# A change to a kernel

A Trainium2 kernel in Tile for eight cores. Each change is traced through the code before it is run; then its result is given, and at the end why.

## The reference

~~~python
import math
import jax, jax.numpy as jnp
from jax import lax
import numpy as np
D_MODEL = 1024
BATCH = 1
SEQ = 2048
DEPTH = 1
EXPAND = 2
D_INNER = EXPAND * D_MODEL
D_SB = D_INNER // 2
D_SSD = D_INNER - D_SB
SB_HEAD_DIM = 64
SB_HEADS = D_SB // SB_HEAD_DIM
SB_BLOCK = 128
SSD_HEAD_DIM = 64
SSD_HEADS = D_SSD // SSD_HEAD_DIM
SSD_GROUPS = 2
SSD_STATE = 128
SSD_CHUNK = 128
CONV_W = 4
CONV_DIM = D_SSD + 2 * SSD_GROUPS * SSD_STATE
D_IN_PROJ = 4 * D_SB + D_SSD + CONV_DIM + SSD_HEADS
EPS = 1e-6
kernel_name = "hymba_stickbreaking_ssd_layer"
def rmsnorm(x, w):
    xf = x.astype(jnp.float32)
    y = xf * lax.rsqrt(jnp.mean(xf * xf, axis=-1, keepdims=True) + EPS)
    return (y * w.astype(jnp.float32)).astype(x.dtype)
def causal_depthwise_conv(u, w, b):
    l = u.shape[1]
    up = jnp.pad(u, ((0, 0), (CONV_W - 1, 0), (0, 0)))
    out = b
    for i in range(CONV_W):
        out = out + up[:, i:i + l] * w[i]
    return out
def stick_breaking_attention(q, k, v):
    b, l, h, d = q.shape
    nb = l // SB_BLOCK
    scale = 1.0 / math.sqrt(d)
    qb = q.astype(jnp.float32).reshape(b, nb, SB_BLOCK, h, d).transpose(1, 0, 2, 3, 4)
    kf = k.astype(jnp.float32)
    vf = v.astype(jnp.float32)
    key_pos = jnp.arange(l)
    def block(args):
        qi, i = args
        z = jnp.einsum('bqhd,bkhd->bhqk', qi, kf) * scale
        q_pos = i * SB_BLOCK + jnp.arange(SB_BLOCK)
        mask = key_pos[None, :] < q_pos[:, None]
        log_keep = jnp.where(mask, jax.nn.log_sigmoid(-z), 0.0)
        rest = lax.cumsum(log_keep, axis=3, reverse=True) - log_keep
        w = jnp.where(mask, jnp.exp(jax.nn.log_sigmoid(z) + rest), 0.0)
        return jnp.einsum('bhqk,bkhd->bqhd', w, vf)
    o = lax.map(block, (qb, jnp.arange(nb)))
    return o.transpose(1, 0, 2, 3, 4).reshape(b, l, h, d)
def ssd_chunked(xh, dt, a, Bm, Cm):
    b, l, h, p = xh.shape
    g, n = Bm.shape[2], Bm.shape[3]
    hpg = h // g
    c = l // SSD_CHUNK
    Q = SSD_CHUNK
    x = (xh.astype(jnp.float32) * dt[..., None]).reshape(b, c, Q, g, hpg, p)
    dA = (dt * a).reshape(b, c, Q, g, hpg).transpose(0, 1, 3, 4, 2)
    Bc = Bm.astype(jnp.float32).reshape(b, c, Q, g, n)
    Cc = Cm.astype(jnp.float32).reshape(b, c, Q, g, n)
    a_cs = jnp.cumsum(dA, axis=-1)
    seg = a_cs[..., :, None] - a_cs[..., None, :]
    tri = jnp.tril(jnp.ones((Q, Q), dtype=bool))
    Lmat = jnp.exp(jnp.where(tri, seg, -jnp.inf))
    cb = jnp.einsum('bctgn,bcsgn->bcgts', Cc, Bc)
    wts = cb[:, :, :, None] * Lmat
    y_diag = jnp.einsum('bcgkts,bcsgkp->bctgkp', wts, x)
    decay_to_end = jnp.exp(a_cs[..., -1:] - a_cs)
    states = jnp.einsum('bcsgn,bcgks,bcsgkp->bcgkpn', Bc, decay_to_end, x)
    chunk_decay = jnp.exp(a_cs[..., -1])
    def step(carry, inp):
        st, dec = inp
        return carry * dec[..., None, None] + st, carry
    init = jnp.zeros((b, g, hpg, p, n), jnp.float32)
    _, states_in = lax.scan(step, init, (jnp.moveaxis(states, 1, 0), jnp.moveaxis(chunk_decay, 1, 0)))
    states_in = jnp.moveaxis(states_in, 0, 1)
    y_off = jnp.einsum('bctgn,bcgkpn,bcgkt->bctgkp', Cc, states_in, jnp.exp(a_cs))
    return (y_diag + y_off).reshape(b, l, h, p)
def hybrid_layer(x, norm_w, w_in, q_norm_w, k_norm_w, conv_w, conv_b, dt_bias,
                 A_log, D_skip, sb_norm_w, ssd_norm_w, w_out):
    b, l, _ = x.shape
    hn = rmsnorm(x, norm_w)
    proj = hn @ w_in
    i1 = D_SB; i2 = 2 * D_SB; i3 = 3 * D_SB; i4 = 4 * D_SB
    i5 = i4 + D_SSD; i6 = i5 + CONV_DIM
    q, k, v, z_sb, z_ssd, xBC, dt_raw = jnp.split(proj, [i1, i2, i3, i4, i5, i6], axis=-1)
    q = rmsnorm(q.reshape(b, l, SB_HEADS, SB_HEAD_DIM), q_norm_w)
    k = rmsnorm(k.reshape(b, l, SB_HEADS, SB_HEAD_DIM), k_norm_w)
    v = v.reshape(b, l, SB_HEADS, SB_HEAD_DIM)
    o_sb = stick_breaking_attention(q, k, v).reshape(b, l, D_SB).astype(x.dtype)
    y_sb = rmsnorm(o_sb * jax.nn.silu(z_sb), sb_norm_w)
    xBC = jax.nn.silu(causal_depthwise_conv(xBC, conv_w, conv_b))
    xs, Bm, Cm = jnp.split(xBC, [D_SSD, D_SSD + SSD_GROUPS * SSD_STATE], axis=-1)
    xs = xs.reshape(b, l, SSD_HEADS, SSD_HEAD_DIM)
    dt = jax.nn.softplus(dt_raw.astype(jnp.float32) + dt_bias.astype(jnp.float32))
    a = -jnp.exp(A_log.astype(jnp.float32))
    y = ssd_chunked(xs, dt, a,
                    Bm.reshape(b, l, SSD_GROUPS, SSD_STATE),
                    Cm.reshape(b, l, SSD_GROUPS, SSD_STATE))
    y = y + D_skip.astype(jnp.float32)[:, None] * xs.astype(jnp.float32)
    y = y.reshape(b, l, D_SSD).astype(x.dtype)
    y_ssd = rmsnorm(y * jax.nn.silu(z_ssd), ssd_norm_w)
    mixed = jnp.concatenate([y_sb, y_ssd], axis=-1)
    return x + mixed @ w_out
def setup_float32(seed: int = 0) -> dict:
    key = jax.random.key(0)
    ks = jax.random.split(key, 14)
    f32 = jnp.float32
    x = jax.random.normal(ks[0], (BATCH, SEQ, D_MODEL), f32)
    norm_w = 1.0 + 0.02 * jax.random.normal(ks[1], (DEPTH, D_MODEL), f32)
    w_in = jax.random.normal(ks[2], (DEPTH, D_MODEL, D_IN_PROJ), f32) * D_MODEL ** -0.5
    q_norm_w = 1.0 + 0.02 * jax.random.normal(ks[3], (DEPTH, SB_HEAD_DIM), f32)
    k_norm_w = 1.0 + 0.02 * jax.random.normal(ks[4], (DEPTH, SB_HEAD_DIM), f32)
    conv_w = jax.random.normal(ks[5], (DEPTH, CONV_W, CONV_DIM), f32) * CONV_W ** -0.5
    conv_b = 0.01 * jax.random.normal(ks[6], (DEPTH, CONV_DIM), f32)
    u = jax.random.uniform(ks[7], (DEPTH, SSD_HEADS), f32)
    dt0 = jnp.exp(u * (math.log(0.1) - math.log(0.001)) + math.log(0.001))
    dt_bias = dt0 + jnp.log(-jnp.expm1(-dt0))
    A_log = jnp.log(jax.random.uniform(ks[8], (DEPTH, SSD_HEADS), f32, minval=1.0, maxval=16.0))
    D_skip = 1.0 + 0.02 * jax.random.normal(ks[9], (DEPTH, SSD_HEADS), f32)
    sb_norm_w = 1.0 + 0.02 * jax.random.normal(ks[10], (DEPTH, D_SB), f32)
    ssd_norm_w = 1.0 + 0.02 * jax.random.normal(ks[11], (DEPTH, D_SSD), f32)
    w_out = jax.random.normal(ks[12], (DEPTH, D_INNER, D_MODEL), f32) * D_INNER ** -0.5
    return {"x": x, "norm_w": norm_w, "w_in": w_in, "q_norm_w": q_norm_w,
            "k_norm_w": k_norm_w, "conv_w": conv_w, "conv_b": conv_b,
            "dt_bias": dt_bias, "A_log": A_log, "D_skip": D_skip,
            "sb_norm_w": sb_norm_w, "ssd_norm_w": ssd_norm_w, "w_out": w_out}
def reference_float32(x, norm_w, w_in, q_norm_w, k_norm_w, conv_w, conv_b, dt_bias,
              A_log, D_skip, sb_norm_w, ssd_norm_w, w_out):
    for layer in range(DEPTH):
        x = hybrid_layer(x, norm_w[layer], w_in[layer], q_norm_w[layer], k_norm_w[layer],
                         conv_w[layer], conv_b[layer], dt_bias[layer], A_log[layer],
                         D_skip[layer], sb_norm_w[layer], ssd_norm_w[layer], w_out[layer])
    return x
_drawn_inputs = setup_float32
def setup_float32(seed=0):
    import zlib
    import numpy as np
    out = dict(_drawn_inputs(seed))
    spreads = {}
    factors = {'q_norm_w': 8.0,
     'k_norm_w': 8.0,
     'conv_b': 7.279,
     'D_skip': 7.032,
     'sb_norm_w': 5.843,
     'ssd_norm_w': 5.686}
    for name, (base, spread) in spreads.items():
        noise = np.random.default_rng([zlib.crc32(name.encode()), seed]).standard_normal(out[name].shape)
        drawn = base * np.exp(spread * noise) if base else spread * noise
        out[name] = __import__('jax').numpy.asarray(drawn.astype(out[name].dtype))
    for name, factor in factors.items():
        out[name] = (out[name] * factor).astype(out[name].dtype)
    return out
def setup_inputs():
    return {k: jnp.asarray(v).astype(jnp.bfloat16) for k, v in setup_float32(0).items()}
def reference(**inputs):
    out = reference_float32(**{k: v.astype(jnp.float32) for k, v in inputs.items()})
    return jax.tree.map(lambda v: v.astype(jnp.bfloat16), out)
~~~

## The kernel

This version passes the check below. Parts that the changes do not touch are left out, as marked.

~~~python
from concourse import bass, mybir
F32 = mybir.dt.float32
BF = mybir.dt.bfloat16
AF = mybir.ActivationFunctionType
ALU = mybir.AluOpType
AX = mybir.AxisListType
EPS = 1e-6
NEG = -29952.0
def input_shard_spec():
    return {}
def hi16(ap):
    names = " ".join("abcd"[i] for i in range(len(ap.shape) - 2))
    v = ap.bitcast(BF)
    return v.rearrange(f"p {names} (f two) -> p {names} f two", two=2)[..., 1]
def kernel(tc, ins, outs):
    nc = tc.nc
    x, w_in, w_out, out = ins["x"], ins["w_in"], ins["w_out"], outs[0]
    PS = bass.MemoryType.PSUM
    groups = [list(range(8))]
    pid = nc.sync.partition_id()
    pid_act = nc.scalar.partition_id()
    NoSync = mybir.DependencyInfo(mybir.DependencyClass.NoSync, mybir.DependencyReason.DATA)
    def after(inst, prev):
        tc.add_manual_dep(inst.ins, prev.ins.name, NoSync, reason="engine order")
# ... lines 25 to 28 left out
    with es, nc.allow_non_contiguous_dma(reason="small parameter loads"):
        cst = es.enter_context(tc.tile_pool(name="cst", bufs=1))
        per = es.enter_context(tc.tile_pool(name="per", bufs=1))
        ps = es.enter_context(tc.tile_pool(name="ps", bufs=1, space=PS))
        spp = es.enter_context(tc.tile_pool(name="spp", bufs=1))
        lat = spp
        def k2(name, shape, dt=F32):
            return spp.tile(shape, dt, name=name, tag="k2", bufs=7)
        def mmt(name, dt=F32, tag="mm", bufs=2):
            return ps.tile([128, 512 if dt == F32 else 1024], dt, name=name, tag=tag, bufs=bufs)
        st = per.tile([128, 2, 2, 1024], BF, name="st", tag="st", bufs=1)
# ... lines 40 to 42 left out
        ident = cst.tile([128, 128], BF, name="ident")
        nc.gpsimd.memset(ident[:], 0.0)
        nc.gpsimd.affine_select(out=ident[:], in_=ident[:], compare_op=ALU.not_equal, fill=1.0, base=0, pattern=[[-1, 128]], channel_multiplier=1)
        mhalf = cst.tile([128, 8], F32, name="mhalf")
        nc.vector.memset(mhalf[:], -0.5)
        nw = cst.tile([128, 8], BF, name="nw")
        nc.sync.dma_start(out=nw[:], in_=ins["norm_w"][0, :].rearrange("(k p) -> p k", p=128))
        W1 = per.tile([128, 8, 386], BF, name="W1", tag="W1", bufs=1)
        W2 = per.tile([128, 8, 256], BF, name="W2", tag="W2", bufs=1)
        W3 = per.tile([128, 8, 192], BF, name="W3", tag="W3", bufs=1)
        grp4 = pid // 4 * 4
        def wload(dst, off):
            n = dst.shape[2]
            return nc.sync.dma_start(out=dst, in_=w_in[0, :, bass.ds(off, n)].rearrange("(k p) c -> p k c", p=128))
# ... lines 57 to 59 left out
        qkw = cst.tile([128, 2], BF, name="qkw")
        hp = cst.tile([128, 3, 2], BF, name="hp")
        cw = cst.tile([128, 2, 5], BF, name="cw")
        onw = cst.tile([128, 16], BF, name="onw")
        def rsq(dst, src, scale, n):
            nc.gpsimd.tensor_scalar(out=dst, in0=src, scalar1=scale, scalar2=EPS, op0=ALU.mult, op1=ALU.add)
            nc.gpsimd.tensor_tensor(out=dst, in0=dst, in1=mhalf[:, 0:n], op=ALU.pow)
        def late_loads(behind):
            ld = []
            for h in range(2):
                ld.append(nc.sync.dma_start(out=qkw[h * 64:h * 64 + 64, 0:1], in_=ins["q_norm_w"][0, :].rearrange("(p o) -> p o", o=1)))
                ld.append(nc.sync.dma_start(out=qkw[h * 64:h * 64 + 64, 1:2], in_=ins["k_norm_w"][0, :].rearrange("(p o) -> p o", o=1)))
            for i, nm in enumerate(("dt_bias", "A_log", "D_skip")):
                ld.append(nc.sync.dma_start(out=hp[:, i, :], in_=ins[nm][0:1, bass.ds(pid * 2, 2)].to_broadcast([128, 2])))
            ld.append(wload(W3[:, :, 0:128], pid * 128 + 5120))
            ld.append(wload(W3[:, :, 128:160], pid * 32 + 6144))
            ld.append(wload(W3[:, :, 160:192], pid * 32 + 6400))
            for i, rows, off in ((0, slice(0, 128), pid * 128), (1, slice(0, 32), pid * 32 + 1024), (1, slice(32, 64), pid * 32 + 1280)):
                n = rows.stop - rows.start
                ld.append(nc.sync.dma_start(out=cw[rows, i, 0:4], in_=ins["conv_w"][0, :, bass.ds(off, n)].rearrange("w p -> p w")))
                ld.append(nc.sync.dma_start(out=cw[rows, i, 4:5], in_=ins["conv_b"][0, bass.ds(off, n)].rearrange("(p o) -> p o", o=1)))
            for s in range(2):
                ld.append(wload(W2[:, :, s * 128:(s + 1) * 128], pid * 128 + (3 + s) * 1024))
            ld.append(nc.sync.dma_start(out=onw[:, 0:8], in_=ins["sb_norm_w"][0, :].rearrange("(k p) -> p k", p=128)))
            ld.append(nc.sync.dma_start(out=onw[:, 8:16], in_=ins["ssd_norm_w"][0, :].rearrange("(k p) -> p k", p=128)))
            for i in ld:
                tc.add_manual_dep(i.ins, behind.ins.name, mybir.DependencyInfo(mybir.DependencyClass.Sync, mybir.DependencyReason.DATA), reason="behind the all-gather")
        hT = [per.tile([128, 8, 8, 128], BF, name=f"hT{p}", tag="big", bufs=2) for p in range(2)]
        hown = [st[:, 1, p, :].rearrange("p (k t) -> p k t", k=8) for p in range(2)]
        for p in range(2):
            ssx = cst.tile([128, 1], F32, name=f"ssx{p}")
            hn = k2("hn", [128, 1024], BF)
            nc.scalar.activation(hn[:], xo[:, p, :], AF.Square, accum_out=ssx[:])
            rx = cst.tile([128, 1], F32, name=f"rx{p}")
            rsq(rx[:], ssx[:], 1.0 / 1024, 1)
            nc.vector.tensor_scalar(out=hn[:], in0=xo[:, p, :], scalar1=rx[:], scalar2=None, op0=ALU.mult)
            tpp = mmt("tpx", BF)
            for k in range(8):
                nc.tensor.transpose(tpp[:, k * 128:(k + 1) * 128], hn[:, k * 128:(k + 1) * 128], ident[:])
            hw = nc.vector.tensor_tensor(out=hown[p], in0=tpp[:].rearrange("p (k t) -> p k t", k=8),
                                         in1=nw[:].unsqueeze(2).to_broadcast([128, 8, 128]), op=ALU.mult)
# ... lines 101 to 104 left out
        def h_tile(T, k):
            return hT[T // 8][:, T % 8, k, :]
        late_loads(hw)
        ones = cst.tile([128, 128], BF, name="ones")
        nc.vector.memset(ones[:], 1.0)
        nones = cst.tile([128, 128], BF, name="nones")
        nc.vector.memset(nones[:], -1.0)
        ntri = cst.tile([128, 128], BF, name="ntri")
        nc.gpsimd.affine_select(out=ntri[:], in_=nones[:], compare_op=ALU.is_gt, fill=0.0, base=0, pattern=[[-1, 128]], channel_multiplier=1)
        zero = cst.tile([128, 128], BF, name="zero")
        nc.vector.memset(zero[:], 0.0)
        sbmask = cst.tile([128, 128], BF, name="sbmask")
        nc.gpsimd.affine_select(out=sbmask[:], in_=zero[:], compare_op=ALU.is_gt, fill=NEG, base=0, pattern=[[1, 128]], channel_multiplier=-1)
        sdmask = cst.tile([128, 128], BF, name="sdmask")
        nc.gpsimd.affine_select(out=sdmask[:], in_=zero[:], compare_op=ALU.is_ge, fill=NEG, base=0, pattern=[[1, 128]], channel_multiplier=-1)
        onesf = cst.tile([128, 128], F32, name="onesf")
        nc.vector.memset(onesf[:], 1.0)
        triuf = cst.tile([128, 128], F32, name="triuf")
        nc.gpsimd.affine_select(out=triuf[:], in_=onesf[:], compare_op=ALU.is_ge, fill=0.0, base=0, pattern=[[1, 128]], channel_multiplier=-1)
        triu = cst.tile([128, 128], BF, name="triu")
        nc.vector.tensor_copy(triu[:], triuf[:])
        qz = [per.tile([128, 2048], BF, name=f"qz{h}") for h in range(2)]
        for h in range(2):
            nc.vector.memset(qz[h][64 - 64 * h:128 - 64 * h, :], 0.0)
        kT = per.tile([128, 2048], BF, name="kT")
        v = per.tile([128, 16, 128], BF, name="v")
        dtr = per.tile([128, 16, 2], F32, name="dtr")
        wqk = cst.tile([128, 1], F32, name="wqk")
        nc.vector.tensor_scalar(out=wqk[:], in0=qkw[:, 0:1], scalar1=qkw[:, 1:2], scalar2=0.125, op0=ALU.mult, op1=ALU.mult)
        def proj_qkv(T):
# ... lines 135 to 144 left out
            ss = cst.tile([128, 4], F32, name="ssq", tag="ssq", bufs=4)
            red = nc.vector.tensor_reduce(ss[:], sq, axis=AX.X, op=ALU.add)
            rq = cst.tile([128, 4], F32, name="rq", tag="rq", bufs=4)
            rsq(rq[:], ss[:], 1.0 / 64, 4)
            def scaled(nxt=None):
                qn = spp.tile([128, 4, 64], BF, name="qn", tag="qn", bufs=4)
                i = nc.vector.tensor_tensor(out=qn[:], in0=raw, in1=rq[:].unsqueeze(2).to_broadcast([128, 4, 64]), op=ALU.mult)
                if nxt is not None:
                    after(i, nxt)
                return qn
            return scaled, red
        def turn_qk(T, qn):
            tq = mmt("tq", BF, tag="tp", bufs=1)
            qf = qn[:].rearrange("p a b -> p (a b)")
            nc.tensor.transpose(tq[:, 0:128], qf[:, 0:128], ident[:])
            nc.tensor.transpose(tq[:, 128:256], qf[:, 128:256], ident[:])
            sl = slice(T * 128, T * 128 + 128)
            for h in range(2):
                hs = slice(64 * h, 64 * h + 64)
                nc.vector.tensor_scalar(out=qz[h][hs, sl], in0=tq[hs, 0:128], scalar1=wqk[hs, :], scalar2=None, op0=ALU.mult)
            nc.scalar.copy(kT[:, sl], tq[:, 128:256])
        xbc_t = per.tile([128, 3, 2048], BF, name="xbc", tag="xbc", bufs=1)
        xbc = [xbc_t[:, i, :] for i in range(3)]
        cwf = cst.tile([128, 2, 5], F32, name="cwf")
# ... lines 169 to 171 left out
        U = {}
        NCH = (128, 64)
        conv_out = [xbc[0], None]
        def proj_xbc(i, q4):
            n = NCH[i]
            if q4 == 0:
                dgs[i] = spp.tile([128, 4, 128], BF, name="dg", tag="dg", bufs=2)
                for t in range(4):
                    nc.vector.tensor_scalar(out=dgs[i][0:n, t, 0:n], in0=ident[0:n, 0:n], scalar1=cwf[0:n, i, t:t + 1], scalar2=None, op0=ALU.mult)
                if i == 1:
                    bc = per.tile([128, 2048], BF, name="bc", tag="e3", bufs=1)
# ... lines 183 to 186 left out
            u = spp.tile([128, 516], BF, name="U", tag="U", bufs=3)
# ... lines 188 to 193 left out
        def conv(i, q4):
            n = NCH[i]
            cv = mmt("cv")
            for t in range(4):
                nc.tensor.matmul(cv[0:n, :], lhsT=dgs[i][0:n, t, 0:n], rhs=U[i, q4][0:n, t:t + 512], start=(t == 0), stop=(t == 3))
            co = conv_out[i][:, 512 * q4:512 * q4 + 512]
            if i:
                nc.scalar.activation(co, cv[0:n, :], AF.Identity, bias=cwf[0:n, i, 4:5])
            else:
                nc.vector.tensor_scalar(out=co, in0=cv[0:n, :], scalar1=cwf[0:n, i, 4:5], scalar2=None, op0=ALU.add)
            if (i, q4) == (1, 3):
                share_bc()
        bcd = nc.dram_tensor("bc_all", [512, 2048], BF)
        def share_bc():
            with tc.collective(replica_groups=groups, stream=next(stream), shared_outs=[bcd[:, :]], sems=1) as cc:
                (rs,) = cc.sems
                inc = cc.remote_dma_broadcast_einops(bcd[:, :], conv_out[1], remote_sem=rs, repeat="R p f -> S (R p) f")
                cc.wait_inc(rs, inc, acquire=[bcd[:, :]])
            bv = bcd[:, :].rearrange("(r k p) f -> r k p f", k=2, p=32)
            for k in range(2):
                for r in range(4):
                    nc.sync.dma_start(out=xbc[1 + k][32 * r:32 * r + 32, :], in_=bv[bass.ds(grp4 + r, 1), k, :, :].rearrange("o p f -> (o p) f"))
        zh = per.tile([128, 16, 256], BF, name="zh", tag="st", bufs=1)
        def proj_z(T):
            acc = mmt("pz")
            for k in range(8):
                nc.tensor.matmul(acc[:, 0:256], lhsT=h_tile(T, k), rhs=W2[:, k, :], start=(k == 0), stop=(k == 7))
            (nc.scalar.copy if T >= 8 else nc.vector.tensor_copy)(zh[:, T, :], acc[:, 0:256])
        Et = {}
        def alloc_e(Q):
            if Q == 3:
                e3 = per.tile([128, 6, 2048], BF, name="e3", tag="e3", bufs=1)
            for J in range(Q + 1):
                for h in range(2):
                    if J == Q:
                        Et[Q, J, h] = per.tile([128, 1280], BF, name=f"E{Q}{J}{h}", tag="Ed", bufs=4)[:]
                    elif Q == 3:
                        Et[Q, J, h] = e3[:, 2 * J + h, :]
                    else:
                        Et[Q, J, h] = per.tile([128, 2048], BF, name=f"E{Q}{J}{h}", tag="Eo", bufs=4)[:]
        DOFF = [0, 512, 896, 1152]
        def evw(Q, J, h, b):
            if J == Q:
                return Et[Q, J, h][:, DOFF[b]:DOFF[b] + 512 - 128 * b], 128 * b
            return Et[Q, J, h][:, 512 * b:512 * b + 512], 0
        G = {}
        Yd = {}
        class Step:
            def __init__(self, u, Q, j1, h):
                self.u, self.Q, self.j1, self.h = u, Q, j1, h
                self.diag = j1 >= 4 * Q
                self.offs = [max(0, 128 * (j - 4 * Q)) for j in (j1, j1 - 1)]
            def first(self):
                S = spp.tile([128, 1024], F32, name="S", tag="S", bufs=4)
# ... lines 248 to 270 left out
                elif self.j1 > 1:
                    Y = k2("Y", [128, 512])
                    nc.gpsimd.tensor_tensor(out=Y[:], in0=self.S[0], in1=self.S[1], op=ALU.add)
                    self.out = Y[:]
            def grow(self, Y, S):
                n = S.shape[1]
                Y2 = k2("Y", [128, 512])
                nc.gpsimd.tensor_copy(Y2[:, 0:128], S[:, 0:128])
                nc.gpsimd.tensor_tensor(out=Y2[:, 128:n], in0=Y, in1=S[:, 128:n], op=ALU.add)
                return Y2[:, 0:n]
            def second(self):
                for a in range(2):
                    z, S, Y = self.z[a], self.S[a], self.Y[a]
                    n = S.shape[1]
                    nc.tensor.matmul(z[:, 0:n], lhsT=ntri[:], rhs=hi16(S), start=False, stop=True, skip_group_check=True)
                    if Y is not None:
                        nc.tensor.matmul(z[:, n - Y.shape[1]:n], lhsT=nones[:], rhs=hi16(Y), start=False, stop=True, skip_group_check=True)
                    j = self.j1 - a
                    nc.vector.tensor_tensor(out=evw(self.Q, j // 4, self.h, j % 4)[0], in0=z[:, 0:n], in1=S, op=ALU.subtract)
        def carry(Q, J, Ys):
            cs = mmt("cs", tag="cs", bufs=1)
            for h in range(2):
                for i in range(4):
                    nc.tensor.matmul(cs[:, h * 4 + i:h * 4 + i + 1], lhsT=hi16(Ys[h][:, i * 128:(i + 1) * 128]), rhs=ones[:, 0:1], start=True, stop=True)
            if J == 2 * Q:
                G[Q] = cst.tile([128, 6, 8], F32, name=f"R{Q}")
                nc.vector.tensor_copy(G[Q][:, J - 1, :], cs[:, 0:8])
            else:
                nc.vector.tensor_tensor(out=G[Q][:, J - 1, :], in0=cs[:, 0:8], in1=G[Q][:, J, :], op=ALU.add)
        def gates(Q):
            z4 = zh[:, 4 * Q:4 * Q + 4, :]
            nc.scalar.activation(z4, z4, AF.Silu)
        def silu_xbc(i, hf):
            xb = xbc[i][:, 1024 * hf:1024 * hf + 1024]
            nc.scalar.activation(xb, xb, AF.Silu)
        grecv = [[lat.tile([128, 8, 2, 64], BF, name=f"gr{i}{p}") for p in range(2)] for i in range(2)]
        def exchange(i, Q, gsend):
            dst = grecv[i][Q // 2][:, :, Q % 2, :]
            with tc.collective(replica_groups=groups, stream=next(stream), shared_outs=[dst], sems=1) as cc:
                (rs,) = cc.sems
                inc = cc.remote_dma_broadcast_einops(dst, gsend[:], remote_sem=rs, rearrange="R p S f -> S p R f")
                cc.wait_inc(rs, inc, acquire=[dst])
        def send4(i, g, Q):
            tp = mmt("tg", BF, tag="tp", bufs=1)
            for a in range(4):
                nc.tensor.transpose(tp[:, a * 128:(a + 1) * 128], g[:, a, :], ident[:])
            gsend = lat.tile([128, 8, 64], BF, name="gs", tag="gs", bufs=2)
            nc.vector.tensor_copy(gsend[:].rearrange("p a b -> p (a b)"), tp[:, 0:512])
            exchange(i, Q, gsend)
        oacc, Gq = {}, {}
        def exp_g(Q):
            if Q > 0:
                Gq[Q] = cst.tile([128, 6, 2, 4], F32, name=f"G{Q}")
                nc.scalar.activation(Gq[Q][:, 0:2 * Q].rearrange("p a b c -> p (a b c)"), G[Q][:, 0:2 * Q, :].rearrange("p a b -> p (a b)"), AF.Exp, scale=-1.0)
        def exp_e(Q, J, h):
            E = Et[Q, J, h]
            nc.scalar.activation(E, E, AF.Exp)
        def pv(Q, J, half):
# ... lines 329 to 337 left out
            if J == Q:
                oacc[Q] = lat.tile([128, 4, 2, 64], F32, name="oacc", tag="oacc", bufs=2)
# ... lines 340 to 346 left out
        def pv_list(Q):
            r = [(0.9, lambda: pv(Q, Q, (0, 1, 2, 3)))]
            for J in range(Q - 1, -1, -1):
                for half in ((2, 3), (0, 1)):
                    r.append((0.6, lambda J=J, half=half: pv(Q, J, half)))
            return r
        def attn_end(Q):
            g = lat.tile([128, 4, 128], BF, name="gsb", tag="gb", bufs=1)
            nc.vector.tensor_tensor(out=g[:], in0=oacc[Q][:].rearrange("p i h d -> p i (h d)"), in1=zh[:, 4 * Q:4 * Q + 4, 0:128], op=ALU.mult)
            return lambda: send4(0, g, Q)
        dts = per.tile([128, 32], F32, name="dts")
        ab = cst.tile([128, 2], F32, name="ab")
        dtb = dts[:].rearrange("p (a b) -> p a b", b=2)
        dA = lat.tile([128, 16, 2], F32, name="dA")
        dAh = lat.tile([128, 32], BF, name="dAh")
        dAl = lat.tile([128, 32], BF, name="dAl")
        acs = lat.tile([128, 32], F32, name="acs")
        ea = lat.tile([128, 16, 2], F32, name="ea")
        de = lat.tile([128, 16, 2], F32, name="de")
        dec = lat.tile([128, 16, 2], F32, name="dec")
        diagD = cst.tile([128, 128], BF, name="diagD")
        state = lat.tile([128, 128], F32, name="state")
        fl = lambda t: t[:].rearrange("p a b -> p (a b)")
        nab = cst.tile([128, 2], F32, name="nab")
        def ssd_da():
            nc.vector.tensor_tensor(out=dA[:], in0=dtb, in1=nab[:].unsqueeze(1).to_broadcast([128, 16, 2]), op=ALU.mult)
            nc.vector.tensor_copy(dAh[:], fl(dA))
            nc.vector.tensor_tensor(out=dAl[:], in0=fl(dA), in1=dAh[:], op=ALU.subtract)
        def ssd_setup():
# ... lines 376 to 380 left out
            dd = lat.tile([128, 32], F32, name="dd")
# ... lines 382 to 390 left out
        La = [per.tile([128, 4, 2, 2, 128], BF, name=f"L{i}", tag=f"W{1 + 2 * i}", bufs=1) for i in range(0)]
        def ssd_seg(p2):
            c2 = 2 * p2
            if p2 % 4 == 0:
                La.append(per.tile([128, 4, 2, 2, 128], BF, name=f"L{p2 // 4}", tag=("W1", "L1")[p2 // 4], bufs=1))
# ... lines 396 to 405 left out
        def ssd_exp(p2):
            L, seg = Lt[p2]
            nc.scalar.activation(L.rearrange("p c h t -> p (c h t)"), seg[:].rearrange("p a t -> p (a t)"), AF.Exp)
        def ssd_a(p2):
# ... lines 410 to 413 left out
            wt = lat.tile([128, 2, 2, 128], BF, name="wt", tag="wt", bufs=3)
            cbs = lat.tile([128, 2, 128], BF, name="cbs", tag="cbs", bufs=1)
# ... lines 416 to 424 left out
            xdt = lat.tile([128, 4, 64], BF, name="xdt", tag="xdt", bufs=3)
            nc.vector.tensor_tensor(out=xdt[:], in0=tp[:, 0:256].rearrange("p (h d) -> p h d", d=64), in1=dt2, op=ALU.mult)
            bt = lat.tile([128, 256], BF, name="bt", tag="bt", bufs=2)
            nc.scalar.copy(bt[:], tp[:, 256:512])
            xde = lat.tile([128, 4, 64], BF, name="xde", tag="xde", bufs=2)
# ... lines 430 to 433 left out
        def ssd_s(p2):
# ... lines 435 to 439 left out
            for a in range(2):
                c = 2 * p2 + a
                stb = lat.tile([128, 128], BF, name="stb", tag="stb", bufs=6)
# ... lines 443 to 448 left out
        def ssd_b(p2):
            wt, xdt, bt, xde = wts[p2]
            yy = mmt("yy")
            yd, yo = yy[:, 0:256], yy[:, 256:512]
            for a in range(2):
                c = 2 * p2 + a
                cs = slice(c * 128, c * 128 + 128)
                y = yd[:, a * 128:a * 128 + 128]
                nc.tensor.matmul(y, lhsT=xbc[0][:, cs], rhs=diagD[:], start=True, stop=True)
                for h in range(2):
                    nc.tensor.matmul(y[:, 64 * h:64 * h + 64], lhsT=wt[:, a, h, :], rhs=xdt[:, 2 * a + h, :], start=False, stop=True, skip_group_check=True)
                nc.tensor.matmul(yo[:, a * 128:a * 128 + 128], lhsT=xbc[2][:, cs], rhs=stbs[c][:], start=True, stop=True)
            c2 = 2 * p2
            y1 = k2("y1", [128, 4, 64])
            y1f = y1[:].rearrange("p a d -> p (a d)")
            nc.vector.tensor_tensor(out=y1[:], in0=yo.rearrange("p (a d) -> p a d", d=64), in1=ea[:, c2:c2 + 2, :].rearrange("p a b -> p (a b)").unsqueeze(2).to_broadcast([128, 4, 64]), op=ALU.mult)
            nc.vector.tensor_tensor(out=y1f, in0=yd, in1=y1f, op=ALU.add)
            Q, half = divmod(p2, 2)
            if half == 0:
                gss[Q] = lat.tile([128, 4, 128], BF, name="gssd", tag="g", bufs=2)
            g = gss[Q][:, 2 * half:2 * half + 2, :]
            nc.gpsimd.tensor_tensor(out=g, in0=y1f.rearrange("p (a b) -> p a b", a=2), in1=zh[:, c2:c2 + 2, 128:256], op=ALU.mult)
        wo = [None, None]
        onwf = cst.tile([128, 16], F32, name="onwf")
        nc.vector.tensor_copy(onwf[:], onw[:])
        xrs = [None]
        def load_wo():
            xr = per.tile([128, 2, 1024], BF, name="xr", tag="W2", bufs=1)
            xrs[0] = xr
            for Q in range(4):
                nc.sync.dma_start(out=xr[64 * (Q % 2):64 * (Q % 2) + 64, Q // 2, :], in_=x[0, bass.ds(pid * 64 + Q * 512, 64), :])
            for i in range(2):
                wo[i] = per.tile([128, 8, 1024], BF, name=f"wo{i}", tag="big", bufs=2)
            for m in (*range(8, 16), *range(8)):
                w = wo[m // 8][:, m % 8, :]
                nc.sync.dma_start(out=w, in_=w_out[0, m * 128:(m + 1) * 128, :])
        def scale_wo(m):
            w = wo[m // 8][:, m % 8, :]
            if m < 8 and m % 2:
                nc.scalar.activation(w, w, AF.Copy, scale=onwf[:, m:m + 1])
            elif m % 2:
                nc.gpsimd.tensor_scalar(out=w, in0=w, scalar1=onwf[:, m:m + 1], scalar2=None, op0=ALU.mult)
            else:
                nc.vector.tensor_scalar(out=w, in0=w, scalar1=onwf[:, m:m + 1], scalar2=None, op0=ALU.mult)
        def squares(src):
            sq = k2("sqg", [128, src.shape[1], src.shape[2] * (src.shape[3] if len(src.shape) > 3 else 1)], BF)
            dst = sq[:] if len(src.shape) == 3 else sq[:].rearrange("p s (q t) -> p s q t", q=2)
            nc.vector.tensor_tensor(out=dst, in0=src, in1=src, op=ALU.mult)
            return sq
        def rnorm(sq, hs, name):
            sp = mmt("ssg", tag="cs", bufs=1)
            for s in range(8):
                nc.tensor.matmul(sp[hs, 0:1], lhsT=sq[:, s, :], rhs=ones[:, 0:1], start=(s == 0), stop=(s == 7))
            r = cst.tile([128, 1], F32, name=name)
            nc.vector.tensor_copy(r[hs, :], sp[hs, 0:1])
            nc.gpsimd.tensor_scalar(out=r[hs, :], in0=r[hs, :], scalar1=1.0 / 1024, scalar2=EPS, op0=ALU.mult, op1=ALU.add)
            nc.gpsimd.tensor_tensor(out=r[hs, :], in0=r[hs, :], in1=mhalf[hs, 0:1], op=ALU.pow)
            return r
        def half(i, g, hs, base, out, name, done=None):
            sq = squares(g)
            for n, ns in enumerate(NS):
                op = mmt("op", tag="mm", bufs=2)
                for s in range(8):
                    nc.tensor.matmul(op[hs, :], lhsT=g[:, s], rhs=wo[i][:, s, ns], start=(s == 0), stop=(s == 7))
                if n == 0:
                    r = rnorm(sq, hs, name)
                nc.vector.scalar_tensor_tensor(out=out[hs, ns], in0=op[hs, :], scalar=r[hs, :], in1=base[hs, ns], op0=ALU.mult, op1=ALU.add)
                if done:
                    done(ns)
        def share(ob, Q0, nq, ns):
            q0 = Q0 % 2
            if not shared:
                e3 = per.tile([128, 12, 1024], BF, name="ofull", tag="e3", bufs=1)
                shared[0] = e3[:, 0:8, :]
                shared[1] = e3[:, 8:12, :].rearrange("p a (b f) -> p (a b) f", b=2)
                shared[2] = per.tile([128, 8, 512], BF, name="ofull2", tag="xbc", bufs=1)[:]
            ofull = shared[0][:, :, ns] if Q0 < 2 else shared[1 + ns.start // 512]
            P = slice(64 * q0, 64 * q0 + 64 * nq)
            dst = ofull[P]
            with tc.collective(replica_groups=groups, stream=next(stream), shared_outs=[dst], sems=1) as cc:
                (rs,) = cc.sems
                inc = cc.remote_dma_broadcast_einops(dst, ob[P, ns], remote_sem=rs, repeat="R p f -> S p R f")
                cc.wait_inc(rs, inc, acquire=[dst])
            for q in range(nq):
                Q = Q0 + q
                hs = slice(64 * (q0 + q), 64 * (q0 + q) + 64)
                nc.sync.dma_start(out=out[0, Q * 512:Q * 512 + 512, ns].rearrange("(s t) d -> t s d", t=64), in_=ofull[hs])
        shared = {}
        NS = [slice(0, 512), slice(512, 1024)]
        ALL = slice(0, 128)
        def half_ssd(p):
            t = per.tile([128, 1024], F32, name=f"ot{p}", tag=("W3", "L1")[p], bufs=1)
            half(1, grecv[1][p][:], ALL, xrs[0][:, p, :], t, f"rd{p}")
            return t
        def half_sb(p, t):
            ob = ob_[0][:, p, :]
            half(0, grecv[0][p][:], ALL, t, ob, f"rb{p}", lambda ns: share(ob, 2 * p, 2, ns))
        def half_sb_q(Q, t, ob):
            p, q = divmod(Q, 2)
            half(0, grecv[0][p][:, :, q, :], slice(64 * q, 64 * q + 64), t, ob, f"rq{Q}", lambda ns: share(ob, Q, 1, ns))
        fill = []
        credit = [0.0]
        tq_wait, cv_wait = [], []
        def pull(budget):
            credit[0] += budget
            while fill and credit[0] > 0:
                c, f = fill.pop(0)
                f()
                credit[0] -= c
            credit[0] = min(credit[0], 0.0)
        def drain():
            while fill:
                fill.pop(0)[1]()
            credit[0] = 0.0
        sc_wait = []
        def scale_next(red=None):
            if sc_wait:
                T, f = sc_wait.pop(0)
                tq_wait.append((T, f(red)))
        def qkv_piece(T):
            f, red = proj_qkv(T)
            scale_next(red)
            sc_wait.append((T, f))
            if len(tq_wait) > 2:
                turn_qk(*tq_wait.pop(0))
        def turn_next():
            if not tq_wait:
                scale_next()
            if tq_wait:
                turn_qk(*tq_wait.pop(0))
        def xbc_piece(i, q4):
            proj_xbc(i, q4)
            if cv_wait:
                fill.insert(0, (1.05, lambda c=cv_wait.pop(0): conv(*c)))
            cv_wait.append((i, q4))
        u0 = [0]
        STEP = 1.9
        def attend(Q):
            alloc_e(Q)
            steps = []
            for j1 in range(4 * Q + 3, 0, -2):
                for h in range(2):
                    steps.append(Step(u0[0], Q, j1, h))
                    u0[0] += 1
            steps[0].first()
            pend = None
            for u, sp in enumerate(steps):
                pull(STEP)
                if u + 1 < len(steps):
                    steps[u + 1].first()
                sp.second()
                if pend:
                    carry(*pend)
                    pend = None
                J = sp.j1 // 2
                if sp.h == 1 and 0 < J <= 2 * Q:
                    pend = (Q, J, [steps[u - 1].out, sp.out])
            if pend:
                carry(*pend)
        def exps(Q, J):
            for h in range(2):
                exp_e(Q, J, h)
                pull(1.15 if J == Q else 1.8)
        with tc.manual_schedule(engines={mybir.EngineType.PE, mybir.EngineType.Activation}):
            def turns(T1):
                while tq_wait and tq_wait[0][0] <= T1:
                    turn_next()
            def do(c, f):
                fill.append((c, f))
            nc.scalar.activation(ab[:], hp[:, 1, :], AF.Exp)
# ... lines 619 to 637 left out
            attend(2)
            while tq_wait or sc_wait:
                fill.pop(0)[1]()
            nc.scalar.activation(dts[:], dtr[:].rearrange("p a b -> p (a b)"), AF.Softplus)
            ssd_da()
            fill += xb[5:]
            do(1.05, lambda: conv(*cv_wait.pop(0)))
            exps(0, 0)
            exps(2, 2)
# ... lines 647 to 685 left out
            sends = [(0.3, lambda Q=Q: send4(1, gss[Q], Q)) for Q in range(4)]
            do(0.0, lambda: ends.update({0: attn_end(0)}))
            for a in range(11):
                fill.append(order.pop(0))
                if zs and a % 2 == 0:
                    fill.append(zs.pop(0))
                if a == 4:
                    do(0.3, lambda: ends[0]())
            fill += zs
            fill += [order.pop(0), order.pop(0), sends.pop(0)]
            do(0.0, load_wo)
            fill += [order.pop(0), order.pop(0), order.pop(0), order.pop(0), sends.pop(0)]
            attend(3)
            drain()
            pvs = pv_list(3)
            gates(2)
            gates(3)
            do(0.0, lambda: ends.update({2: attn_end(2)}))
            exp_g(3)
            nxt = lambda k: [order.pop(0) for _ in range(min(k, len(order)))]
            fill += nxt(3)
            do(0.3, lambda: ends[2]())
            exps(3, 3)
            do(*pvs.pop(0))
            for J in (2, 1, 0):
                for h in range(2):
                    fill += nxt(2)
                    exp_e(3, J, h)
                    pull(1.8)
                for m in range(8 + 3 * (2 - J), min(16, 11 + 3 * (2 - J))):
                    scale_wo(m)
                fill += [pvs.pop(0), pvs.pop(0)]
                if not order and len(sends) == 2:
                    fill.append(sends.pop(0))
            fill += order
            ts, ob_ = {}, {}
            def alloc_ob():
                ob_[0] = per.tile([128, 2, 1024], BF, name="obs", tag="W1", bufs=1)
            fill += sends
            do(0.0, lambda: ends.update({3: attn_end(3)}))
            for m in range(8):
                do(0.0, lambda m=m: scale_wo(m))
            do(4.5, lambda: ts.update({0: half_ssd(0)}))
            do(0.3, lambda: ends[3]())
            do(0.0, alloc_ob)
            do(4.5, lambda: ts.update({1: half_ssd(1)}))
            do(4.5, lambda: half_sb(1, ts[1]))
            do(4.5, lambda: half_sb_q(0, ts[0], ob_[0][:, 0, :]))
# ... lines 734 to 738 left out
            exps(1, 0)
            fill[0:0] = pvs
            while len(fill) > 1:
                fill.pop(0)[1]()
            attn_end(1)()
            drain()
            half_sb_q(1, ts[0], ob_[0][:, 0, :])
~~~

## The check

Each version is built for the chip and then run in the instruction-level simulator with its race detector on. The run must end, and the outputs must be finite and agree with the reference within bounds. A version can fail by a data race, a semaphore race, a deadlock, NaN or inf, wrong values, a read of memory that it has not written, or a refusal by the build. The simulator fills memory that was never written with NaN and refuses most reads of bytes that still belong to an earlier tile. Tile gives a tile its slot at its first write; tiles of one tag take their slots in the order in which the code first writes them, while other ready work may be reordered; a deadlock over slots is found when the kernel is built. The race detector takes semaphore waits and drains, with what follows from them, as order. Queue order serves between TensorE's matmuls and transposes, except in the row-tile case below; on another engine it does not order a compute instruction's write after an earlier compute instruction's read, whatever the distance. It also counts as data races, when nothing orders them, two engines on one PSUM bank and 32-partition quadrant, reads included; two matmuls from different row tiles of one tiling mode into one bank and quadrant; and two Pool instructions in which different Q7 cores both read or both write the same 16 partitions, the cores being counted from each operand's start partition. A wait on an engine's compute instruction covers its earlier compute instructions. Most reads of SBUF or PSUM bytes last written under another tensor's name are refused, padding included.

## Change 1, to the kernel above

~~~diff
--- before.py
+++ after.py
@@ -47,6 +47,8 @@
         nc.vector.memset(mhalf[:], -0.5)
         nw = cst.tile([128, 8], BF, name="nw")
         nc.sync.dma_start(out=nw[:], in_=ins["norm_w"][0, :].rearrange("(k p) -> p k", p=128))
+        nwf = cst.tile([128, 8], F32, name="nwf")
+        nc.vector.tensor_copy(nwf[:], nw[:])
         W1 = per.tile([128, 8, 386], BF, name="W1", tag="W1", bufs=1)
         W2 = per.tile([128, 8, 256], BF, name="W2", tag="W2", bufs=1)
         W3 = per.tile([128, 8, 192], BF, name="W3", tag="W3", bufs=1)
@@ -59,18 +61,18 @@
         wload(W1[:, :, 384:386], pid * 2 + 6656)
         qkw = cst.tile([128, 2], BF, name="qkw")
         hp = cst.tile([128, 3, 2], BF, name="hp")
+        for i, nm in enumerate(("dt_bias", "A_log", "D_skip")):
+            nc.scalar.dma_start(out=hp[:, i, :], in_=ins[nm][0:1, bass.ds(pid_act * 2, 2)].to_broadcast([128, 2]))
+        for h in range(2):
+            nc.scalar.dma_start(out=qkw[h * 64:h * 64 + 64, 0:1], in_=ins["q_norm_w"][0, :].rearrange("(p o) -> p o", o=1))
+            nc.scalar.dma_start(out=qkw[h * 64:h * 64 + 64, 1:2], in_=ins["k_norm_w"][0, :].rearrange("(p o) -> p o", o=1))
         cw = cst.tile([128, 2, 5], BF, name="cw")
         onw = cst.tile([128, 16], BF, name="onw")
         def rsq(dst, src, scale, n):
-            nc.gpsimd.tensor_scalar(out=dst, in0=src, scalar1=scale, scalar2=EPS, op0=ALU.mult, op1=ALU.add)
-            nc.gpsimd.tensor_tensor(out=dst, in0=dst, in1=mhalf[:, 0:n], op=ALU.pow)
+            a = nc.gpsimd.tensor_scalar(out=dst, in0=src, scalar1=scale, scalar2=EPS, op0=ALU.mult, op1=ALU.add)
+            return a, nc.gpsimd.tensor_tensor(out=dst, in0=dst, in1=mhalf[:, 0:n], op=ALU.pow)
         def late_loads(behind):
             ld = []
-            for h in range(2):
-                ld.append(nc.sync.dma_start(out=qkw[h * 64:h * 64 + 64, 0:1], in_=ins["q_norm_w"][0, :].rearrange("(p o) -> p o", o=1)))
-                ld.append(nc.sync.dma_start(out=qkw[h * 64:h * 64 + 64, 1:2], in_=ins["k_norm_w"][0, :].rearrange("(p o) -> p o", o=1)))
-            for i, nm in enumerate(("dt_bias", "A_log", "D_skip")):
-                ld.append(nc.sync.dma_start(out=hp[:, i, :], in_=ins[nm][0:1, bass.ds(pid * 2, 2)].to_broadcast([128, 2])))
             ld.append(wload(W3[:, :, 0:128], pid * 128 + 5120))
             ld.append(wload(W3[:, :, 128:160], pid * 32 + 6144))
             ld.append(wload(W3[:, :, 160:192], pid * 32 + 6400))
@@ -91,13 +93,18 @@
             hn = k2("hn", [128, 1024], BF)
             nc.scalar.activation(hn[:], xo[:, p, :], AF.Square, accum_out=ssx[:])
             rx = cst.tile([128, 1], F32, name=f"rx{p}")
-            rsq(rx[:], ssx[:], 1.0 / 1024, 1)
+            a, b = rsq(rx[:], ssx[:], 1.0 / 1024, 1)
+            if p == 1:
+                after(a, pw)
+            pw = b
             nc.vector.tensor_scalar(out=hn[:], in0=xo[:, p, :], scalar1=rx[:], scalar2=None, op0=ALU.mult)
             tpp = mmt("tpx", BF)
             for k in range(8):
                 nc.tensor.transpose(tpp[:, k * 128:(k + 1) * 128], hn[:, k * 128:(k + 1) * 128], ident[:])
-            hw = nc.vector.tensor_tensor(out=hown[p], in0=tpp[:].rearrange("p (k t) -> p k t", k=8),
-                                         in1=nw[:].unsqueeze(2).to_broadcast([128, 8, 128]), op=ALU.mult)
+            hw = nc.vector.tensor_tensor(out=hown[p][:, 0:5], in0=tpp[:, 0:640].rearrange("p (k t) -> p k t", k=5),
+                                         in1=nw[:, 0:5].unsqueeze(2).to_broadcast([128, 5, 128]), op=ALU.mult)
+            for k in range(5, 8):
+                nc.scalar.activation(hown[p][:, k], tpp[:, k * 128:k * 128 + 128], AF.Copy, scale=nwf[:, k:k + 1])
             with tc.collective(replica_groups=groups, stream=next(stream), shared_outs=[hT[p][:]], sems=1) as cc:
                 (rs,) = cc.sems
                 inc = cc.remote_dma_broadcast_einops(hT[p][:].rearrange("p r k t -> p r (k t)"), st[:, 1, p, :], remote_sem=rs, repeat="R p f -> S p R f")
@@ -110,17 +117,17 @@
         nones = cst.tile([128, 128], BF, name="nones")
         nc.vector.memset(nones[:], -1.0)
         ntri = cst.tile([128, 128], BF, name="ntri")
-        nc.gpsimd.affine_select(out=ntri[:], in_=nones[:], compare_op=ALU.is_gt, fill=0.0, base=0, pattern=[[-1, 128]], channel_multiplier=1)
+        after(nc.gpsimd.affine_select(out=ntri[:], in_=nones[:], compare_op=ALU.is_gt, fill=0.0, base=0, pattern=[[-1, 128]], channel_multiplier=1), pw)
         zero = cst.tile([128, 128], BF, name="zero")
         nc.vector.memset(zero[:], 0.0)
         sbmask = cst.tile([128, 128], BF, name="sbmask")
-        nc.gpsimd.affine_select(out=sbmask[:], in_=zero[:], compare_op=ALU.is_gt, fill=NEG, base=0, pattern=[[1, 128]], channel_multiplier=-1)
+        after(nc.gpsimd.affine_select(out=sbmask[:], in_=zero[:], compare_op=ALU.is_gt, fill=NEG, base=0, pattern=[[1, 128]], channel_multiplier=-1), pw)
         sdmask = cst.tile([128, 128], BF, name="sdmask")
-        nc.gpsimd.affine_select(out=sdmask[:], in_=zero[:], compare_op=ALU.is_ge, fill=NEG, base=0, pattern=[[1, 128]], channel_multiplier=-1)
+        after(nc.gpsimd.affine_select(out=sdmask[:], in_=zero[:], compare_op=ALU.is_ge, fill=NEG, base=0, pattern=[[1, 128]], channel_multiplier=-1), pw)
         onesf = cst.tile([128, 128], F32, name="onesf")
         nc.vector.memset(onesf[:], 1.0)
         triuf = cst.tile([128, 128], F32, name="triuf")
-        nc.gpsimd.affine_select(out=triuf[:], in_=onesf[:], compare_op=ALU.is_ge, fill=0.0, base=0, pattern=[[1, 128]], channel_multiplier=-1)
+        after(nc.gpsimd.affine_select(out=triuf[:], in_=onesf[:], compare_op=ALU.is_ge, fill=0.0, base=0, pattern=[[1, 128]], channel_multiplier=-1), pw)
         triu = cst.tile([128, 128], BF, name="triu")
         nc.vector.tensor_copy(triu[:], triuf[:])
         qz = [per.tile([128, 2048], BF, name=f"qz{h}") for h in range(2)]
@@ -218,7 +225,7 @@
             acc = mmt("pz")
             for k in range(8):
                 nc.tensor.matmul(acc[:, 0:256], lhsT=h_tile(T, k), rhs=W2[:, k, :], start=(k == 0), stop=(k == 7))
-            (nc.scalar.copy if T >= 8 else nc.vector.tensor_copy)(zh[:, T, :], acc[:, 0:256])
+            (nc.scalar.copy if T >= 11 else nc.vector.tensor_copy)(zh[:, T, :], acc[:, 0:256])
         Et = {}
         def alloc_e(Q):
             if Q == 3:
@@ -484,9 +491,9 @@
                 nc.sync.dma_start(out=w, in_=w_out[0, m * 128:(m + 1) * 128, :])
         def scale_wo(m):
             w = wo[m // 8][:, m % 8, :]
-            if m < 8 and m % 2:
+            if m >= 8 and m % 2 == 0:
                 nc.scalar.activation(w, w, AF.Copy, scale=onwf[:, m:m + 1])
-            elif m % 2:
+            elif m >= 8 or m % 4 == 3:
                 nc.gpsimd.tensor_scalar(out=w, in0=w, scalar1=onwf[:, m:m + 1], scalar2=None, op0=ALU.mult)
             else:
                 nc.vector.tensor_scalar(out=w, in0=w, scalar1=onwf[:, m:m + 1], scalar2=None, op0=ALU.mult)
@@ -506,15 +513,19 @@
             return r
         def half(i, g, hs, base, out, name, done=None):
             sq = squares(g)
-            for n, ns in enumerate(NS):
+            rr = []
+            def piece(n):
+                ns = NS[n]
                 op = mmt("op", tag="mm", bufs=2)
                 for s in range(8):
                     nc.tensor.matmul(op[hs, :], lhsT=g[:, s], rhs=wo[i][:, s, ns], start=(s == 0), stop=(s == 7))
                 if n == 0:
-                    r = rnorm(sq, hs, name)
-                nc.vector.scalar_tensor_tensor(out=out[hs, ns], in0=op[hs, :], scalar=r[hs, :], in1=base[hs, ns], op0=ALU.mult, op1=ALU.add)
+                    rr.append(rnorm(sq, hs, name))
+                nc.vector.scalar_tensor_tensor(out=out[hs, ns], in0=op[hs, :], scalar=rr[0][hs, :], in1=base[hs, ns], op0=ALU.mult, op1=ALU.add)
                 if done:
                     done(ns)
+            piece(0)
+            return lambda: piece(1)
         def share(ob, Q0, nq, ns):
             q0 = Q0 % 2
             if not shared:
@@ -538,14 +549,13 @@
         ALL = slice(0, 128)
         def half_ssd(p):
             t = per.tile([128, 1024], F32, name=f"ot{p}", tag=("W3", "L1")[p], bufs=1)
-            half(1, grecv[1][p][:], ALL, xrs[0][:, p, :], t, f"rd{p}")
-            return t
+            return t, half(1, grecv[1][p][:], ALL, xrs[0][:, p, :], t, f"rd{p}")
         def half_sb(p, t):
             ob = ob_[0][:, p, :]
-            half(0, grecv[0][p][:], ALL, t, ob, f"rb{p}", lambda ns: share(ob, 2 * p, 2, ns))
+            return half(0, grecv[0][p][:], ALL, t, ob, f"rb{p}", lambda ns: share(ob, 2 * p, 2, ns))
         def half_sb_q(Q, t, ob):
             p, q = divmod(Q, 2)
-            half(0, grecv[0][p][:, :, q, :], slice(64 * q, 64 * q + 64), t, ob, f"rq{Q}", lambda ns: share(ob, Q, 1, ns))
+            return half(0, grecv[0][p][:, :, q, :], slice(64 * q, 64 * q + 64), t, ob, f"rq{Q}", lambda ns: share(ob, Q, 1, ns))
         fill = []
         credit = [0.0]
         tq_wait, cv_wait = [], []
@@ -685,52 +695,65 @@
             order.append((0.6, lambda: ssd_b(7)))
             sends = [(0.3, lambda Q=Q: send4(1, gss[Q], Q)) for Q in range(4)]
             do(0.0, lambda: ends.update({0: attn_end(0)}))
-            for a in range(11):
+            fill += zs[:3]
+            zs = zs[3:]
+            do(0.3, lambda: ends[0]())
+            for a in range(16):
                 fill.append(order.pop(0))
                 if zs and a % 2 == 0:
                     fill.append(zs.pop(0))
-                if a == 4:
-                    do(0.3, lambda: ends[0]())
-            fill += zs
-            fill += [order.pop(0), order.pop(0), sends.pop(0)]
-            do(0.0, load_wo)
-            fill += [order.pop(0), order.pop(0), order.pop(0), order.pop(0), sends.pop(0)]
+                    if not zs:
+                        do(0.0, load_wo)
+                if a == 9:
+                    fill.append(sends.pop(0))
+            do(0.5, lambda: scale_wo(8))
+            do(0.5, lambda: scale_wo(9))
+            fill.append(sends.pop(0))
+            for m in range(10, 16):
+                do(0.5, lambda m=m: scale_wo(m))
             attend(3)
             drain()
             pvs = pv_list(3)
+            ts, ob_, later_ = {}, {}, {}
+            def hd(p):
+                ts[p], later_[1, p] = half_ssd(p)
+            def alloc_ob():
+                ob_[0] = per.tile([128, 2, 1024], BF, name="obs", tag="W1", bufs=1)
+            def hq(Q):
+                later_[0, Q] = half_sb_q(Q, ts[0], ob_[0][:, 0, :])
+            def hb():
+                later_[0, 4] = half_sb(1, ts[1])
+            dense = [(2.2, lambda: hd(0)), (2.1, lambda: later_[1, 0]()), (0.0, alloc_ob), (2.2, lambda: hq(0)), (2.1, lambda: later_[0, 0]())]
             gates(2)
             gates(3)
             do(0.0, lambda: ends.update({2: attn_end(2)}))
             exp_g(3)
-            nxt = lambda k: [order.pop(0) for _ in range(min(k, len(order)))]
-            fill += nxt(3)
+            nxt = lambda l, k: [l.pop(0) for _ in range(min(k, len(l)))]
+            fill += nxt(order, 3)
             do(0.3, lambda: ends[2]())
             exps(3, 3)
-            do(*pvs.pop(0))
+            chain = [pvs.pop(0)] + order
             for J in (2, 1, 0):
                 for h in range(2):
-                    fill += nxt(2)
+                    fill += nxt(chain, 2) + nxt(dense, 1)
                     exp_e(3, J, h)
                     pull(1.8)
-                for m in range(8 + 3 * (2 - J), min(16, 11 + 3 * (2 - J))):
+                for m in range(3 * (2 - J), min(8, 3 * (2 - J) + 3)):
                     scale_wo(m)
-                fill += [pvs.pop(0), pvs.pop(0)]
-                if not order and len(sends) == 2:
-                    fill.append(sends.pop(0))
-            fill += order
-            ts, ob_ = {}, {}
-            def alloc_ob():
-                ob_[0] = per.tile([128, 2, 1024], BF, name="obs", tag="W1", bufs=1)
+                chain[0:0] = nxt(pvs, 2)
+                if J == 1:
+                    chain.append(sends.pop(0))
+            while chain or dense:
+                fill += nxt(chain, 2) + nxt(dense, 1)
+            do(0.0, lambda: ends.update({3: attn_end(3)}))
             fill += sends
-            do(0.0, lambda: ends.update({3: attn_end(3)}))
-            for m in range(8):
-                do(0.0, lambda m=m: scale_wo(m))
-            do(4.5, lambda: ts.update({0: half_ssd(0)}))
+            do(2.0, lambda: 0)
             do(0.3, lambda: ends[3]())
-            do(0.0, alloc_ob)
-            do(4.5, lambda: ts.update({1: half_ssd(1)}))
-            do(4.5, lambda: half_sb(1, ts[1]))
-            do(4.5, lambda: half_sb_q(0, ts[0], ob_[0][:, 0, :]))
+            do(2.0, lambda: 0)
+            do(2.2, lambda: hd(1))
+            do(2.1, lambda: later_[1, 1]())
+            do(2.2, hb)
+            do(2.1, lambda: later_[0, 4]())
             attend(1)
             exp_g(1)
             pvs = pv_list(1)
@@ -738,8 +761,7 @@
             fill.insert(0, pvs.pop(0))
             exps(1, 0)
             fill[0:0] = pvs
-            while len(fill) > 1:
-                fill.pop(0)[1]()
+            drain()
             attn_end(1)()
-            drain()
-            half_sb_q(1, ts[0], ob_[0][:, 0, :])
+            hq(1)
+            later_[0, 1]()
~~~

### Trace

1. Hunks in order.
- `nwf`: new fp32 [128, 8] copy of `nw`.
- `hp`, `qkw`: loads moved from `late_loads` on SP to the ACT queue, `hp` indexed by `pid_act`.
- `rsq` returns both Pool instructions; `after` edges use `pw`.
- `hown[p]`: blocks 0-4 on VectorE, blocks 5-7 on ScalarE, both out of `tpp`.
- Four mask `affine_select`s are put behind `pw`.
- `proj_z`: ScalarE copies from T = 11 instead of 8.
- `scale_wo`: engines reassigned.
- `half` is split into `piece(0)` now and `piece(1)` returned; its three callers return it.
- Main order: `load_wo`, `scale_wo`, sends, `hd`, `hq`, `hb` are moved; tags `W1`, `W3`, `L1`, `e3`, `big`, `W2`.
- Tail: `drain`, `attn_end(1)`, `hq(1)`, `later_[0, 1]`.

2. `nwf`. Its writer is `nc.vector.tensor_copy(nwf[:], nw[:])`, after the `nw` load in program order. The reader takes `scale=nwf[:, k:k + 1]`, an fp32 [128, 1] pointer, legal on ScalarE. 32 bytes per partition are added.

3. `hp` and `qkw`. All columns are still written: three rows of `hp`, and two 64-partition halves by two columns of `qkw`. Readers `wqk` and `ab` come later. The register is the ACT one, on the ACT queue. Nothing is lost with the `behind` edge, since it was only an ordering against `hw`.

4. `hown` split. `tpp` is bf16 [128, 1024], 2 KiB, one bank. VectorE reads bytes 0-1279 and ScalarE bytes 1280-2047. Do two readers collide in the bank? The Trainium skill's PSUM page counts even two reads as a collision. They are accesses to one tile, and Tile serializes any same-bank pair of two engines within a tensor. Blocks 0-4 and 5-7 together cover all 1024 columns of `st[:, 1, p, :]` before the broadcast reads them, so both engines' writes are tracked.

5. `after` edges. At p = 0, `pw` becomes the pow; at p = 1 the second `rsq` is put behind it, and the masks behind the second pow. All run on Pool, and neither `rsq` reads a mask. No cycle forms.

6. `proj_z` and `load_wo`. The building of `zs` and `order` is left out. `zs[:3]` goes first, one more at each even `a`, then `load_wo` when `zs` empties, so the last W2 and `hT` reader from this list precedes `xr` and `wo`. The T = 11 boundary fits five entries, T = 11..15: three, then a = 0, 2. `load_wo` then follows order item 3, and `scale_wo(8)` to `scale_wo(15)` follow it and are drained before `drain()` returns.

7. Sends. `sends` is popped at a = 9, after the loop, at J == 1 (behind all of `order` in `chain`), and one is left for `fill += sends`. Whether ten and sixteen items include `ssd_b(1)` and `ssd_b(3)` rests on left-out lines. No finding.

8. `half` split. `rr` is filled in `piece(0)` and read by `piece(1)`; `sq` is read only in `piece(0)`'s `rnorm`. `ts[0]` columns 512-1023 are written by `later_[1, 0]`, which precedes `later_[0, 0]`. That chain holds.

9. `share` early. `hq(0)` calls `share`, which makes `ofull` under tag `e3`, bufs 1, while `Et[3, J, h]` still sits in `e3`. In `fill`, `hq(0)` stands before `pv(3, 1)` and `pv(3, 0)`. Does that close a cycle? The broadcast must wait for the release of `e3`, which waits for `pv(3, 0)` on PE. PE items between are `later_[0, 0]`, the pvs and a send's transposes. Their operands are `wo`, `grecv`, E, `v`, `gss` and `ident`; the broadcast's result feeds only the SP stores. No printed line makes a PE or ACT instruction wait for it. `obs` on tag W1 waits for the readers of `L0`, pairs 0-3, which stand early. No cycle is shown.

10. `wo[0]` scaling against `hq(0)`. `hq(0)` runs `half(0, ...)`, whose matmuls read `wo[0][:, s, ns]` for s = 0..7, so `scale_wo(0)` to `scale_wo(7)` must already be issued. They are issued directly: J = 2 gives 0, 1, 2; J = 1 gives 3, 4, 5; J = 0 gives 6, 7, after both pulls of J = 0. `dense` gives one entry per trip: `hd(0)`, `later_[1, 0]`, `alloc_ob`, and at J = 1, h = 1 `hq(0)`. So `hq(0)` is in `fill` for three pulls before `scale_wo(6)`. Can a pull reach it?

11. The credit by hand. Let the three order items in front cost x and the later ones as below. Items before `hq(0)` with known cost: 0.3 (`ends[2]`), 0.9 (first pv), 2.2 (`hd(0)`), 2.1, two pvs at 0.6 and `alloc_ob` 0: 6.7 in all. At most eight order items precede it: three, then one and two at J = 2 (one place is the pv), and two at J = 1 h = 1; two more places at J = 1 h = 0 go to the pvs. That is 3 + 1 + 2 + 2 = 8. Credit up to and including the J = 0, h = 1 pull: 2 × 1.15 + 6 × 1.8 = 13.1. With no credit lost, `hq(0)` runs early if eight order items cost under 6.4, 0.8 each.

12. Costs. `ssd_b` is printed at 0.6 for eight matmuls. The others' costs are left out. Taking 0.6 as a trial value for all: the two 1.15 pulls run the first five items (spent 2.1, the surplus dropped to 0). J = 2, h = 0: 1.8 - 0.9 - 0.6 - 2.2 = -1.9. h = 1: -0.1, none run. J = 1, h = 0: 1.7 - 0.6 - 0.6 - 2.1 = -1.6. h = 1: 0.2, one pv, -0.4. `scale_wo(3..5)`. J = 0, h = 0: 1.4, pv 0.8, `alloc_ob`, order 0.2, order -0.4. J = 0, h = 1: 1.4, and `hq(0)` runs. Only afterwards does the code call `scale_wo(6)` and `scale_wo(7)`. At 0.7 each, 12.3 is spent, still below 13.1 even without loss.

13. Effect. Tile keeps program order of accesses, so the matmuls of s = 6, 7 in `piece(0)` read raw `w_out` blocks and the scaling follows as a write after a read. `sb_norm_w` is about 5.8, so two of eight blocks enter about 5.8 times too small in rows 0-511, columns 0-511. The result is finite and has no race. `piece(1)` is unaffected if it comes later.

14. The tail. `hq(1)` and `hb` come after all scaling, and `drain()` precedes `attn_end(1)`. `hd(1)` takes tag L1 after `order` is exhausted. These close.

15. Weighing. The splits on ScalarE and VectorE close through same-bank ordering. The early `e3` claim shows no cycle. The remaining fault is `hq(0)` ahead of `scale_wo(6)` and `scale_wo(7)`; it depends on unprinted costs averaging below 0.8, which the printed 0.6 makes likely. The forecast is finite wrong values in the first 512 rows.

Verdict before the run: it gives wrong values (chance of passing: 25 in 100).

### Result

The version gave wrong values.

~~~text
AssertionError: relative error 1.039898e-01 > 2e-2
assert 0.10398975728918314 < 0.02
~~~

## Trying a fix

Steps 10 to 13 found this fault. The relative error 1.039898e-01 is about the 0.104 that two unscaled blocks of `wo[0]` in one eighth of the output give. The repair is to issue all eight scalings before `hq(0)` enters `fill`, whatever the unprinted costs.

~~~diff
--- before.py
+++ after.py
@@ -735,10 +735,10 @@
             chain = [pvs.pop(0)] + order
             for J in (2, 1, 0):
+                for m in range(4 * (2 - J), min(8, 4 * (2 - J) + 4)):
+                    scale_wo(m)
                 for h in range(2):
                     fill += nxt(chain, 2) + nxt(dense, 1)
                     exp_e(3, J, h)
                     pull(1.8)
-                for m in range(3 * (2 - J), min(8, 3 * (2 - J) + 3)):
-                    scale_wo(m)
                 chain[0:0] = nxt(pvs, 2)
                 if J == 1:
~~~

Blocks 0 to 3 are now scaled before the pulls of J = 2 and blocks 4 to 7 before those of J = 1, while `hq(0)` is first appended at J = 1, h = 1. No credit can reverse that. These scalings use only VectorE and Pool, need only the loaded `wo[0]` and `onwf`, and add no tile. The PE and ACT orders stay unchanged. The main risk is a smaller numerical fault hidden by the first. Chance of passing: 92 in 100.

The patched version passed the check.

The pass confirms that scaling all eight blocks before `hq(0)` is queued removes the wrong values; no hunk was tested alone, and the patched version was not run on a chip. It is a cure: the program order itself changes. Given up is the three, three, two spread of the `scale_wo` calls between the `exp_e` groups, for four and four. The calls could also stand in the `hq(0)` entry of `dense`.

## Why change 1 failed

The rule comes from how Tile orders accesses: a matmul uses the bytes that the last write before it in program order left, and Tile keeps a later write behind that read. The original kernel queued its eight scalings of `wo[0]` in `fill` ahead of `half_sb` and `half_sb_q`, so no amount of credit could reverse them. A chip would be harmed too, since the instruction order itself is wrong.

The trace in hindsight. The forecast was right. Steps 10 to 13 decided it, with the right cause and the right region of the output.

The trial cost of 0.6 in step 12 was a guess from `ssd_b`. The message's size agrees with two unscaled blocks, so with a run of `hq(0)` in one of the two pulls of J = 0; it does not tell which. Step 6 (the `zs` entries) and step 7 rested on left-out lines. Step 9's list of PE items leaves out any `order` items that still stand in `chain` after `hq(0)`; their number also rests on left-out lines.

Change 1's own run ended and reached the comparison of values, so step 9's doubt about a cycle is settled for that order. The patched version keeps all of change 1 apart from the place and grouping of the eight scalings. Its pass shows that these hunks together meet no fault under the check; it does not test any of them by itself, nor the counts taken from left-out lines.

To carry over. When work is moved into a credit-driven filler queue and the in-place preparation of its operands is called directly between pulls, count the credit to see whether a pull can issue the consumer before the last preparing call; dependency tracking keeps whatever order results.
